# A change to a kernel

A Trainium2 kernel in raw Bass. Each change is traced through the code before it is run; then its result is given, and at the end why.

## The inputs

From the reference program:

~~~python
D_MODEL = 1024
BATCH = 1
SEQ = 256
DEPTH = 2
N_EVEN = (DEPTH + 1) // 2
N_ODD = DEPTH // 2
GLA_HEADS = 4
GLA_DK = 64
GLA_DV = 128
GLA_GATE_RANK = 16
GLA_GATE_TAU = 16.0
GLA_CHUNK = 64
DSA_HEADS = 4
DSA_HEAD_DIM = 128
IDX_HEADS = 8
IDX_DIM = 64
DSA_TOPK = 256
POOL_WINDOWS = (2, 4, 8, 16)
POOL_GROUPS = 4
POOL_CH = 128
SB_HEADS = 4
SB_HEAD_DIM = 128
BLOCK_Q = 128
ROPE_THETA = 10000.0
NORM_EPS = 1e-6
D_FF = ((8 * D_MODEL + 3 * 256 - 1) // (3 * 256)) * 256
AB_SPLITS = (GLA_HEADS * GLA_DK, GLA_HEADS * GLA_DK, GLA_HEADS * GLA_DV, GLA_GATE_RANK,
             GLA_HEADS * GLA_DV,
             DSA_HEADS * DSA_HEAD_DIM, DSA_HEADS * DSA_HEAD_DIM, DSA_HEADS * DSA_HEAD_DIM,
             IDX_HEADS * IDX_DIM, IDX_DIM, IDX_HEADS)
AB_IN = sum(AB_SPLITS)
D_MIX_AB = GLA_HEADS * GLA_DV + DSA_HEADS * DSA_HEAD_DIM
CD_SPLITS = (POOL_GROUPS * POOL_CH, SB_HEADS * SB_HEAD_DIM, SB_HEADS * SB_HEAD_DIM,
             SB_HEADS * SB_HEAD_DIM)
def setup_inputs(seed=0):
    out = dict(first_inputs(seed))
    for name, value in second_inputs(seed + 1).items():
        if name != "x":
            out[name + "_2"] = value
    return out
def setup_inputs(seed=0):
    import zlib
    import numpy as np
    out = dict(_drawn_inputs(seed))
    spreads = {}
    factors = {'gla_gate_b': 8.0,
     'dsa_q_norm': 5.413,
     'dsa_k_norm': 6.76,
     'sb_q_norm': 5.036,
     'sb_k_norm': 4.875,
     'lambda_q1_2': 6.035,
     'lambda_k1_2': 5.227,
     'lambda_q2_2': 2.91,
     'attn_subln_g_2': 4.968,
     'ffn_norm_g_2': 4.506,
     'final_norm_g_2': 2.716}
    for name, (base, spread) in spreads.items():
        noise = np.random.default_rng([zlib.crc32(name.encode()), seed]).standard_normal(out[name].shape)
        drawn = base * np.exp(spread * noise) if base else spread * noise
        out[name] = __import__('jax').numpy.asarray(drawn.astype(out[name].dtype))
    for name, factor in factors.items():
        out[name] = (out[name] * factor).astype(out[name].dtype)
    return out
~~~

## The kernel

This version passes the check below. Parts that the changes do not touch are left out, as marked.

~~~python
import math
import concourse.bass as bass
from concourse import mybir
from concourse.alu_op_type import AluOpType as ALU
F32 = mybir.dt.float32
F32R = mybir.dt.float32r
I32 = mybir.dt.int32
ACT = mybir.ActivationFunctionType
AX = mybir.AxisListType.X
T = 256
M = 16
L = T + M
D = 1024
KC = D // 128
# ... lines 15 to 40 left out
VECS = [
    ("ada_b", 96), ("mix_norm", 16), ("ffn_norm", 16), ("gla_out", 1), ("dsa_q", 1), ("dsa_k", 1),
    ("pool_scale", 4), ("sb_q", 1), ("sb_k", 1), ("mix2", 8), ("subln", 1), ("ffn2", 8),
    ("conv", 12), ("lam", 4),
]
def offsets(table):
    at, out = 0, {}
    for name, n in table:
        out[name] = (at, n)
        at += n
    return out, at
# ... lines 52 to 72 left out
LOADS += ["sq", ("ada", 1, 4), ("ada", 1, 5), "sk", "su", ("ada", 1, 6), ("ada", 1, 7), "sv", ("ada", 1, 8), ("ada", 1, 9)]
# ... lines 74 to 82 left out
ADA_AT = {x: n for n, x in enumerate(ADAS)}
SPLIT = ("q2", "k2", "v2", "cx", "cc", "cb")
SPLIT_UNITS = [(name, z) for name in SPLIT for z in range(4)]
SPLIT_AT = {x: n for n, x in enumerate(SPLIT_UNITS)}
NSPLIT = 6
# ... lines 88 to 94 stand in the diff
def ffn_units():
    out = []
    for i in range(12):
        if i < 11:
            out += [("up", i, j, u) for j in range(2) for u in range(2)]
# ... lines 100 to 104 left out
def sa_done(layer, part):
    return 2 * layer + part + 2
class Use:
    def __init__(self, t, full, n, taken, before, done):
        self.t, self.full, self.n, self.taken, self.before, self.done = t, full, n, taken, before, done
    def v(self, *shape):
        a = self.t[:, 0:math.prod(shape)]
        if len(shape) == 1:
            return a
        if len(shape) == 2:
            return a.rearrange("p (a b) -> p a b", b=shape[1])
        return a.rearrange("p (a b c) -> p a b c", b=shape[1], c=shape[2])
class Banks:
    def __init__(self, nc):
        self.t = [nc.alloc_psum_tensor(f"P{i}", [128, 512], F32) for i in range(NBANK)]
        self.full = [nc.alloc_semaphore(f"full{i}") for i in range(NBANK)]
        self.taken = [nc.alloc_semaphore(f"taken{i}") for i in range(NBANK)]
        self.n_full, self.n_taken = [0] * NBANK, [0] * NBANK
        self.turn, self.held, self.uses = 0, {}, {}
    def take(self, key, takers=1, hold=False):
        while self.turn % NBANK in self.held.values():
            self.turn += 1
        i = self.turn % NBANK
        self.turn += 1
        before = self.n_taken[i]
        self.n_full[i] += 1
        self.n_taken[i] += takers
        if hold:
            self.held[key] = i
        assert key not in self.uses, key
        self.uses[key] = Use(self.t[i], self.full[i], self.n_full[i], self.taken[i], before, self.n_taken[i])
        return self.uses[key]
    def drop(self, key):
        del self.held[key]
    def __getitem__(self, key):
        return self.uses[key]
class Slot:
    def __init__(self, t, sem, n, prev, r=None):
        self.t, self.sem, self.n, self.prev, self.left, self.r = t, sem, n, prev, None, r
    def v(self, a, b):
        return self.t[:, 0:a * b].rearrange("p (a b) -> p a b", b=b)
    def up(self):
        return self.t.rearrange("p (k u f) -> p k u f", k=KC, u=2)
class Ring:
    def __init__(self, nc):
# ... lines 150 to 154 left out
        for j, key in enumerate(LOADS):
# ... lines 156 to 160 left out
class Scratch:
    def __init__(self, t):
        self.t, self.at = t, 0
    def take(self, *shape, at=None):
        n = math.prod(shape)
        o = self.at if at is None else at
        if at is None:
            self.at += n
        a = self.t[:, o:o + n]
        if len(shape) == 1:
            return a
        names = "abcd"[:len(shape)]
        spec = f"p ({' '.join(names)}) -> p {' '.join(names)}"
        return a.rearrange(spec, **{c: s for c, s in zip(names[1:], shape[1:])})
def flat(a):
    return a.rearrange("p a b -> p (a b)")
def bc(ap, *shape):
    return ap.to_broadcast([128, *shape])
SEMS = [
    "first_used", "vecs", "cols_in", "cond_in", "ones_in", "consts", "x", "pos", "narrow", "small", "gup", "later", "poolw", "ex0", "ex1", "ex2", "ex3", "ex4", "last0", "last1", "last2", "last3", "last4", "last5", "lastu0", "lastu1", "out",
    "czeros", "cols", "cond", "ada", "mod", "xr", "sa", "square", "squares", "ln", "rs", "hs", "hn",
# ... lines 182 to 188 stand in the diff
class Kit:
    def __init__(self, nc, A, out):
        sbt = nc.alloc_sbuf_tensor
        self.A, self.out = A, out
        self.sem = {n: nc.alloc_semaphore(n) for n in SEMS}
# ... lines 194 to 198 left out
        self.SA = sbt("SA", [128, 4, 8], F32)
# ... lines 200 to 203 left out
        self.RS = sbt("RS", [128, 4, L + REST], F32)[:, :, 0:L]
# ... lines 205 to 209 left out
        self.HX = self.H[:, :, M:L]
        self.WS = self.HWC[:, KC * L:KC * (L + SMALL)].rearrange("p (k t) -> p k t", k=KC)
        self.CL = self.HWC[:, KC * (L + SMALL):KC * (L + SMALL) + LN]
        self.X = sbt("X", [128, KC, L], F32)
        self.ring = Ring(nc)
        self.banks = Banks(nc)
# ... lines 216 to 220 left out
        self.ffn = []
        for i in (1, 3):
            with nc.sbuf_tensor(f"SCR{i}", [128, 2600], F32) as t:
                with nc.sbuf_tensor(f"SCF{i}", [128, 4096 + 5 * 2048 + 3072], F32R) as r:
                    self.ffn.append(FfnViews(Scratch(t), Scratch(r)))
            if i == 1:
                with nc.sbuf_tensor("SCR2", [128, 21400], F32) as t:
                    self.cd = CdViews(Scratch(t))
# ... lines 229 to 234 left out
        self.COSR, self.SINR, self.RS2 = (self.RS[:, i, :] for i in (1, 2, 3))
# ... lines 236 to 242 left out
        self.first = {x: Slot(t, self.sem[f"ex{i}"], 16, None) for i, (x, t) in enumerate(zip(keys, places))}
        for x, p, i in zip(BESIDE, keys[3:5], (3, 4)):
            self.first[x] = Slot(places[i], self.sem[f"ex{i}"], 32, self.first[p])
# ... lines 246 to 254 left out
    def shift(self, layer, part):
        return self.MOD[:, layer, 24 * part:24 * part + 8]
    def weight_at(self, x, e, i):
        return self.first.get((x, e, i)) or self.ring[x, e, i]
# ... lines 259 to 264 left out
class AbViews:
    def __init__(self, s):
# ... lines 267 to 270 left out
        self.RL = s.take(4, 256, at=s.at)
# ... lines 272 to 275 left out
        self.QA, self.KA = s.take(4, T, at=s.at), s.take(4, T, at=s.at + 1024)
        self.BT = s.take(8, 64)
        self.E1, self.E2, self.E3, self.E4 = (s.take(8, 64) for _ in range(4))
        self.LG1 = s.take(4, 256, at=s.at)
        self.GQ, self.GK = s.take(2, T), s.take(2, T)
        self.VA, self.LG0 = s.take(2, 512, at=s.at), s.take(4, 128, at=s.at + 1024)
# ... lines 282 to 284 left out
        self.S = s.take(3, 2, 128)
# ... lines 286 to 295 left out
        assert s.at <= 21440, s.at
# ... lines 297 to 304 left out
        self.UN = r.take(NU, 2, 1024)
        self.HR = r.take(NHD, 2, T)
        self.HF = s.take(2, T)
        self.SG = s.take(4, T)
class CdViews:
# ... lines 310 to 316 stand in the diff
        self.Z, self.LB, self.AB = s.take(4, 384), s.take(4, 384), s.take(4, 384)
        self.W4 = [self.WA, s.take(4, L), s.take(4, L), s.take(4, L)]
        assert s.at <= 21400, s.at
class DiffViews:
    def __init__(self, t, r, a, p, s, h):
# ... lines 322 to 329 left out
        self.Q, self.K = h[:, 0:4, :], h[:, 4:8, :]
# ... lines 331 to 333 left out
        assert t.at <= 2600 and s.at <= 21440 - 2600 - 6144 - 2 * KC * L, (t.at, s.at)
class ExpertViews:
    def __init__(self, s):
# ... lines 337 to 342 left out
        assert 4 + KC * L <= s.at, s.at
        self.GAIN, self.SEL, self.RQ = s.take(KC), s.take(16), s.take(3, 3)
        assert s.at <= 2432, s.at
        s.at = 2432
        self.EX = [s.take(SLOT, at=s.at), s.take(SLOT, at=s.at + SLOT)]
        o = s.at + 2 * SLOT
        self.OG, self.OGT, self.Y = s.take(3, E_N * 64), s.take(8, L), s.take(2, D)
        assert s.at <= o, s.at
        s.at = o
        self.XF = s.take(2, D, at=s.at)
        self.FT = s.take(3, D)
        self.XG = [s.take(KC, (GATHERS[0][1] - GATHERS[0][0]) * CAP)]
        s.at = 14336
        self.EX.append(s.take(SLOT, at=s.at))
# ... lines 357 to 359 left out
        self.XT = s.take(512, at=s.at)
        self.HD = [s.take(16, CAP), odd]
        self.ss, self.fr = s.take(2, 2), s.take(2, 4)
        assert s.at <= 21440, s.at
def pe_bank(nc, k, key, takers=1, hold=False):
    u = k.banks.take(key, takers, hold)
    if u.before:
        nc.tensor.wait_ge(u.taken, u.before)
    return u
# ... lines 369 to 371 left out
def pe_chunk(nc, k, key, wap, j, h, n, hn=None, busy=0):
    u = pe_bank(nc, k, key)
    pe_busy(nc, k, u, busy)
    for c in range(KC):
        if hn is not None:
            nc.tensor.wait_ge(k.sem["hn"], hn + c + 1)
        ins = nc.tensor.matmul(u.t[:, 0:n], wap[:, c, j * 128:(j + 1) * 128], h[:, c, :], start=c == 0, stop=c == KC - 1)
    ins.then_inc(u.full, 1)
    return u
# ... lines 381 to 383 left out
        ins = nc.tensor.matmul(u.t[0:m, :], h[:, c, r:r + m], wap[:, c, :], start=c == 0, stop=c == KC - 1)
    ins.then_inc(u.full, 1)
    return u
class PeStat:
    def __init__(self, nc, k, name, c0):
        self.nc, self.k, self.name, self.c0, self.n, self.u = nc, k, name, c0, 0, None
    def upto(self, n):
        nc, k, c0 = self.nc, self.k, self.c0
        if self.u is None and n > 0:
            self.u = pe_bank(nc, k, ("rms", self.name), hold=True)
        while self.n < n:
            c = self.n
            nc.tensor.wait_ge(k.sem["square"], SQ[self.name] + c + 1)
            ins = nc.tensor.matmul(self.u.t[:, 0:L - c0], k.cc("ones"), k.H[:, c, c0:L], start=c == 0, stop=c == KC - 1)
            self.n += 1
            if self.n == KC:
                ins.then_inc(self.u.full, 1)
                k.banks.drop(("rms", self.name))
# ... lines 402 to 409 left out
def pe_out_stat(nc, k, name, c0):
    u = pe_bank(nc, k, ("rms", name))
    nc.tensor.wait_ge(k.sem["squares"], 6 * OUT_STATS.index(name) + 6)
    nc.tensor.matmul(u.t[:, 0:L - c0], k.cc("ones"), k.H[:, 0, c0:L], start=True, stop=False)
    nc.tensor.wait_ge(k.sem["square"], SQ[name] + KC)
    nc.tensor.matmul(u.t[:, 0:L - c0], k.cc("ones"), k.H[:, KC - 1, c0:L], start=False, stop=True).then_inc(u.full, 1)
# ... lines 416 to 421 left out
        w.left = (u.full, u.n)
def pe_ab(nc, k):
    pe, s, v, P, ring = nc.tensor, k.sem, k.ab, k.banks, k.ring
# ... lines 425 to 436 left out
        w.left = (u.full, u.n)
# ... lines 438 to 445 left out
    def narrow(half):
        if half == 0:
            pe.wait_ge(s["narrow"], 16)
        for c in range(4 * half, 4 * half + 4):
            pe.wait_ge(s["hn"], HN["mix0"] + c + 1)
# ... lines 451 to 479 left out
        ins = pe.matmul(u.t[:, 256 * i:256 * i + 256], v.G1[0:17, i * 128:(i + 1) * 128], k.GUP[0:17, :], start=True, stop=True)
    ins.then_inc(u.full, 1)
    def chunk(name, j):
        w = ring[name]
        if j == 0:
            pe.wait_ge(w.sem, w.n)
        u = pe_chunk(nc, k, (name, j), w.v(KC, 512), j, k.HX, T)
        if j == 3:
            w.left = (u.full, u.n)
# ... lines 489 to 493 left out
        ins = pe.transpose(u.v(2, 8)[:, i, :], v.IWR[0:8, i * 128:(i + 1) * 128], k.cc("ident")[0:8, 0:8])
# ... lines 495 to 518 left out
    w.left = (u.full, u.n)
# ... lines 520 to 604 left out
    w.left = (u.full, u.n)
# ... lines 606 to 653 left out
    w.left = (bb[3].full, bb[3].n)
# ... lines 655 to 658 left out
    w.left = (u.full, u.n)
    pe_out_stat(nc, k, "ffn0", M)
def flat8(a):
    return a.rearrange("p (a c) d -> p a (c d)", c=4)
def pe_ffn(nc, k, layer):
    pe, s, v, P = nc.tensor, k.sem, k.ffn[layer], k.banks
    left = k.unit_left[layer]
# ... lines 666 to 673 left out
    def alone(ins, n):
        singles[0] += 1
        ins.then_inc(s["unit"], 1)
        left[n] = (s["unit"], layer * 43 + singles[0])
    def gate_up_first():
        uses = [pe_bank(nc, k, ("gu", layer, j)) for j in range(2)]
        units = [unit() for _ in range(4)]
        pe_busy(nc, k, uses[0], 8)
        for c in range(KC):
            pe.wait_ge(s["hh"], 8 * layer + c + 1)
            for n, uh, ul in units:
                o = uses[n // 2].t[:, (n % 2) * T:(n % 2 + 1) * T]
                pe.matmul(o, uh[:, c * 128:(c + 1) * 128], v.HH[:, 0, c, :], start=c == 0 and n % 2 == 0, stop=False, skip_group_check=True)
                pe.matmul(o, ul[:, c * 128:(c + 1) * 128], v.HH[:, 0, c, :], start=False, stop=False, skip_group_check=True)
        for n, uh, ul in units:
            o = uses[n // 2].t[:, (n % 2) * T:(n % 2 + 1) * T]
# ... lines 690 to 695 left out
            else:
                u = uses[n // 2]
                ins.then_inc(u.full, 1)
                left[n] = (u.full, u.n)
    def gate_up(i):
        for j in range(2):
# ... lines 702 to 707 left out
                    pe.matmul(o, wh, v.HH[:, 0, c, :], start=c == 0, stop=False)
                    pe.matmul(o, wh, v.HH[:, 1, c, :], start=False, stop=False)
                    ins = pe.matmul(o, wl, v.HH[:, 0, c, :], start=False, stop=c == KC - 1)
                if z == 0:
                    alone(ins, n)
# ... lines 713 to 719 stand in the diff
            n, uh, ul = unit()
            pe.wait_ge(s["hid"], base_f + f + 1)
            for m in range(8):
                o = bb[m // 2].t[:, (m % 2) * T:(m % 2 + 1) * T]
                wh, wl = uh[:, m * 128:(m + 1) * 128], ul[:, m * 128:(m + 1) * 128]
                pe.matmul(o, wh, v.HR[:, f % NHD, 0, :], start=f == 0 and m % 2 == 0, stop=False, skip_group_check=True)
                pe.matmul(o, wh, v.HR[:, f % NHD, 1, :], start=False, stop=False, skip_group_check=True)
# ... lines 727 to 734 stand in the diff
    gate_up_first()
    for i in range(1, 11):
# ... lines 737 to 758 stand in the diff
        chunk("sk", j)
    chunk("su", 0)
    pe_norm(nc, k, "sk0", v.bufs[0][:, 0, :], "nsq", 9)
    pe_norm(nc, k, "sk1", v.bufs[1][:, 0, :], "nsq", 10)
# ... lines 763 to 765 left out
    for hd in range(4):
        u = pe_bank(nc, k, ("z", hd))
        pe.matmul(u.t[:, 0:256], v.K[:, hd, 0:128], v.Q[:, hd, :], start=True, stop=True)
        pe.matmul(u.t[:, 256:384], v.K[:, hd, 128:256], v.Q[:, hd, 128:256], start=True, stop=True).then_inc(u.full, 1)
    chunk("su", 3)
    w = ring["sv"]
    pe.wait_ge(w.sem, w.n)
    pe_rows(nc, k, ("sv", 0), w.v(KC, 512), k.HX, 0, 128)
    after = k.cc("after")
    for hd in range(4):
        u = pe_bank(nc, k, ("stick", hd))
        pe.wait_ge(s["lsig"], 4 * hd + 4)
# ... lines 778 to 780 left out
    u = pe_rows(nc, k, ("sv", 1), w.v(KC, 512), k.HX, 128, 128)
    w.left = (u.full, u.n)
    for hd in range(4):
        u = pe_bank(nc, k, ("values", hd))
        pe.wait_ge(s["stick"], 2 * hd + 2)
# ... lines 786 to 793 left out
    for g in range(4):
        u = pe_bank(nc, k, ("pooled", g))
        pe.matmul(u.t[:, 0:T], v.PW[:, g, :], v.W4[g][:, g, M:L], start=True, stop=True).then_inc(u.full, 1)
# ... lines 797 to 799 left out
    pe_out_proj(nc, k, "cd", [("cdo", 0), ("cdo", 1)], v.MIX, T)
    pe_out_stat(nc, k, "ffn1", M)
def pe_diff(nc, k):
    pe, s, v, P, ring = nc.tensor, k.sem, k.diff, k.banks, k.ring
# ... lines 804 to 807 left out
    def roots_turned():
        u = pe_bank(nc, k, "rt")
        pe.wait_ge(s["rs"], rms_done("mix2"))
        for i, (r, m) in enumerate(TILES):
# ... lines 812 to 817 left out
    def first():
        uses = [pe_bank(nc, k, ("q2", j)) for j in range(4)]
        P.turn = P.held["ffn", 1, 0]
        for i in range(4):
            P.drop(("ffn", 1, i))
        units = [parts("q2", j) for j in range(4)]
        for c in range(KC):
            pe.wait_ge(s["dhh"], c + 1)
            for u, (uh, ul) in zip(uses, units):
                pe.matmul(u.t[:, 0:L], uh[:, c * 128:(c + 1) * 128], v.HH[:, c, :], start=c == 0, stop=False)
                pe.matmul(u.t[:, 0:L], ul[:, c * 128:(c + 1) * 128], v.HH[:, c, :], start=False, stop=False)
        pe_out_stat(nc, k, "mix2", 0)
        lam()
        for j, (u, (uh, ul)) in enumerate(zip(uses, units)):
            for c in range(KC):
                if j == 0:
                    pe.wait_ge(s["dhl"], c + 1)
                ins = pe.matmul(u.t[:, 0:L], uh[:, c * 128:(c + 1) * 128], v.HL[:, c, :], start=False, stop=c == KC - 1)
            ins.then_inc(u.full, 1)
            k.split_left[SPLIT_AT["q2", j]] = (u.full, u.n)
        ring["q2"].left = (u.full, u.n)
    def chunk(name, j):
        u = pe_bank(nc, k, (name, j))
        uh, ul = parts(name, j)
        for c in range(KC):
            wh, wl = uh[:, c * 128:(c + 1) * 128], ul[:, c * 128:(c + 1) * 128]
            pe.matmul(u.t[:, 0:L], wh, v.HH[:, c, :], start=c == 0, stop=False)
            pe.matmul(u.t[:, 0:L], wh, v.HL[:, c, :], start=False, stop=False)
            ins = pe.matmul(u.t[:, 0:L], wl, v.HH[:, c, :], start=False, stop=c == KC - 1)
        ins.then_inc(u.full, 1)
        k.split_left[SPLIT_AT[name, j]] = (u.full, u.n)
        if j == 3:
            ring[name].left = (u.full, u.n)
# ... lines 851 to 948 left out
def pe_experts(nc, k):
    pe, s, v, P, ring = nc.tensor, k.sem, k.ex, k.banks, k.ring
# ... lines 951 to 957 left out
        ins = pe.matmul(u.t[o:o + n, 0:L], k.HWC[:, a:a + n], k.X[:, c, :], start=c < 4, stop=c >= 4)
    ins.then_inc(u.full, 1)
    u = pe_bank(nc, k, ("rms", "ffn2"))
    pe.wait_ge(s["squares"], 6 * OUT_STATS.index("ffn2") + 6)
    for i, (r, m) in enumerate(TILES):
        pe.matmul(u.t[:, i:i + 1], k.HWC[:, r:r + 128], ones[:, 0:1], start=i == 0, stop=False, skip_group_check=True)
    pe.wait_ge(s["square"], SQ["ffn2"] + KC)
    for i, (r, m) in enumerate(TILES):
        ins = pe.matmul(u.t[0:m, i:i + 1], k.H[:, KC - 1, r:r + m], ones[:, 0:1], start=False, stop=True, skip_group_check=True)
# ... lines 967 to 972 left out
        ins = pe.matmul(u.v(3, 16)[0:m, i, :], v.LG[:, r:r + m], v.SEL, start=True, stop=True)
# ... lines 974 to 986 left out
        ins = pe.transpose(u.t[0:16, r:r + m], v.AFF[0:m, i, :], ident[0:m, 0:m])
# ... lines 988 to 993 left out
        ins = pe.transpose(u.v(3, 16)[0:m, i, :], v.WK[0:16, 6 + r:6 + r + m], ident[0:16, 0:16])
# ... lines 995 to 1070 left out
        wg.left = wu.left = (u.full, u.n)
# ... lines 1072 to 1078 left out
    def down(e, i, u):
# ... lines 1080 to 1085 left out
        for c in range(4):
# ... lines 1087 to 1089 left out
            first, end = i == 0 and c == 0, i == 3 and c == 3
# ... lines 1091 to 1161 left out
def act_rms(nc, k, name, ps, n, a):
    i, s, u = RMS_AT[name], k.sem, k.banks["rms", name]
    nc.scalar.wait_ge(u.full, u.n)
    nc.scalar.activation(a, ps, ACT.Ln, bias=k.cc("eps"), scale=1.0 / n).then_inc(s["ln"], 1)
    nc.scalar.wait_ge(s["ln"], 2 * i + 1)
    nc.scalar.activation(a, a, ACT.Exp, scale=-0.5).then_inc(s["ln"], 1)
# ... lines 1168 to 1171 left out
def act_square(nc, k, c0, c, u=None, n=None):
    if u is not None:
        nc.scalar.wait_ge(u.taken, u.done if n is None else n)
    nc.scalar.activation(k.H[:, c, c0:L], k.X[:, c, c0:L], ACT.Square).then_inc(k.sem["square"], 1)
def act_shift(nc, k, name, layer):
    nc.scalar.wait_ge(k.sem["sa"], sa_done(layer, 0))
    for c in range(KC):
        nc.scalar.wait_ge(k.sem["hs"], HS[name] + c + 1)
        h = k.H[:, c, M:L]
        nc.scalar.activation(h, h, ACT.Identity, bias=k.shift(layer, 0)[:, c:c + 1]).then_inc(k.sem["hn"], 1)
def act_ab(nc, k, high):
    act, s, v, P = nc.scalar, k.sem, k.ab, k.banks
# ... lines 1184 to 1192 left out
    for c in range(KC):
        if c % 4 == 0:
            act.wait_ge(s["sa"], 1 + c // 4)
# ... lines 1196 to 1199 left out
        act.activation(h, h, ACT.Identity, bias=k.shift(0, 0)[:, c:c + 1], scale=k.SA[:, 0, c:c + 1]).then_inc(s["hn"], 1)
# ... lines 1201 to 1208 left out
    act.activation(v.GT, v.GT, ACT.Exp, scale=-1.0).then_inc(s["gate_a"], 1)
    act.wait_ge(s["gate_a"], 1)
    act.activation(v.GT, v.GT, ACT.Ln, bias=k.cc("one")).then_inc(s["gate_a"], 1)
# ... lines 1212 to 1220 left out
    def chunk(name, j, dst, scale=1.0):
        act_out(nc, P[name, j], dst, P[name, j].t[:, 0:T], scale=scale)
# ... lines 1223 to 1229 left out
    act.activation(v.E2, v.E1, ACT.Exp, scale=-1.0).then_inc(s["decay_a"], 1)
# ... lines 1231 to 1241 left out
    def relu(i, grp):
        nk = 128 * (i + 1)
        turn = {(1, 0): 0, (1, 1): 1, (0, 0): 2, (0, 1): 3}[i, grp]
        act.wait_ge(s["score"], (0, 5, 9, 13)[turn]) if turn else act.wait_ge(P["decay"].full, P["decay"].n)
# ... lines 1246 to 1313 left out
class ActHigh:
    def __init__(self, nc, k, layer):
        self.nc, self.k, self.layer, self.n = nc, k, layer, 0
    def upto(self, n):
        nc, k, layer = self.nc, self.k, self.layer
        v = k.ffn[layer]
        while self.n < min(n, NUNIT):
            kind, i, j, z = UNITS[self.n]
            w, o = k.ring[kind, layer, i], v.UN[:, self.n % NU, 0, :]
            if (j, z) == (0, 0):
                nc.scalar.wait_ge(w.sem, w.n)
            if self.n >= NU:
                nc.scalar.wait_ge(*k.unit_left[layer][self.n - NU])
            if kind == "up":
                nc.scalar.activation(o.rearrange("p (k n) -> p k n", k=KC), w.up()[:, :, z, j * 128:(j + 1) * 128],
                                     ACT.Copy).then_inc(k.sem["hi"], 1)
            else:
                nc.scalar.activation(o, w.v(2, 1024)[:, j, :], ACT.Copy).then_inc(k.sem["hi"], 1)
            self.n += 1
class ActSplit:
    def __init__(self, nc, k):
        self.nc, self.k, self.n = nc, k, 0
    def upto(self, n):
        nc, k = self.nc, self.k
        while self.n < n:
            name, z = SPLIT_UNITS[self.n]
            w = k.ring[name]
            if z == 0:
                nc.scalar.wait_ge(w.sem, w.n)
            if self.n >= NSPLIT:
                nc.scalar.wait_ge(*k.split_left[self.n - NSPLIT])
            nc.scalar.activation(k.split_hi[self.n % NSPLIT], w.t[:, z * 1024:(z + 1) * 1024], ACT.Copy).then_inc(k.sem["split_hi"], 1)
            self.n += 1
def act_ffn(nc, k, layer, high, split):
    act, s, v, P = nc.scalar, k.sem, k.ffn[layer], k.banks
    name = ("ffn0", "ffn1")[layer]
    act.wait_ge(s["sa"], sa_done(layer, 1))
    act_stat(nc, k, name, M)
    for c in range(KC):
        act.wait_ge(s["hs"], HS[name] + c + 1)
        act.activation(v.HH[:, 0, c, :], k.H[:, c, M:L], ACT.Identity, bias=k.shift(layer, 1)[:, c:c + 1]).then_inc(s["hh"], 1)
    act_table(nc, SET_SILU)
    used = 0
    for i in range(12):
# ... lines 1358 to 1371 left out
        if i:
            for j in range(2):
                high.upto(used + 1)
                used += 1
                if i < 11 or j == 0:
                    high.upto(used + NU - 1)
                if i == 11 and j == 1:
                    if layer:
# ... lines 1380 to 1388 stand in the diff
        u = P["ffn", 1, c // 2]
        act.wait_ge(u.taken, u.done - 1 + c % 2)
        act.activation(v.HH[:, c, :], k.X[:, c, :], ACT.Copy, scale=k.vv("mix2", c, c + 1)).then_inc(s["dhh"], 1)
    for c in range(KC + 2):
        if c < KC:
            gained(c)
        if c >= 2:
            act_square(nc, k, 0, c - 2)
def act_cd(nc, k, high):
    act, s, v, P = nc.scalar, k.sem, k.cd, k.banks
    act_stat(nc, k, "mix1", M)
    act_shift(nc, k, "mix1", 1)
    def chunk(name, j, dst):
        act_out(nc, P[name, j], dst, P[name, j].t[:, 0:T])
# ... lines 1403 to 1410 stand in the diff
    act_head(nc, k, "sq0", v.bufs[0])
    act_head(nc, k, "sq1", v.bufs[1])
    for j in range(1, 4):
        chunk("sk", j, v.K[:, j, :])
    act.wait_ge(P["sk", 3].taken, P["sk", 3].done)
# ... lines 1416 to 1419 left out
    chunk("su", 0, v.U[:, 0, M:L])
    act_head(nc, k, "sk0", v.bufs[0])
    act_head(nc, k, "sk1", v.bufs[1])
    chunk("su", 1, v.U[:, 1, M:L])
    chunk("su", 2, v.U[:, 2, M:L])
    for hd in range(4):
        u = P["z", hd]
        act.wait_ge(u.full, u.n)
        act.activation(v.Z[:, hd, :], u.t[:, 0:384], ACT.Copy, scale=128.0 ** -0.5).then_inc(s["sabs"], 1)
        act.activation(v.AB[:, hd, :], u.t[:, 0:384], ACT.Abs, scale=128.0 ** -0.5).then_inc(u.taken, 1)
        act.wait_ge(u.taken, u.done)
        act.activation(v.AB[:, hd, :], v.AB[:, hd, :], ACT.Exp, scale=-1.0).then_inc(s["sabs"], 1)
        act.wait_ge(s["sabs"], 3 * hd + 2)
        act.activation(v.AB[:, hd, :], v.AB[:, hd, :], ACT.Ln, bias=k.cc("one")).then_inc(s["sabs"], 1)
    chunk("su", 3, v.U[:, 3, M:L])
    act_out(nc, P["sv", 0], v.V[:, 0, :], P["sv", 0].t[:, :])
    for hd in range(4):
        u = P["stick", hd]
        act.wait_ge(u.taken, u.done)
        act.activation(v.LB[:, hd, :], v.LB[:, hd, :], ACT.Exp).then_inc(s["sexp"], 1)
# ... lines 1440 to 1442 left out
    for g in range(4):
        act_out(nc, P["pooled", g], v.MIX[:, g, :], P["pooled", g].t[:, 0:T], scale=k.vv("pool_scale", g, g + 1))
    high.upto(NU)
    for c in range(KC):
        act_square(nc, k, M, c, P["cd", "out", c])
def act_diff(nc, k, split):
    act, s, v, P = nc.scalar, k.sem, k.diff, k.banks
    act_stat(nc, k, "mix2", 0)
    act_out(nc, P["lam"], v.LM[:, 2:4], P["lam"].t[:, 0:2], ACT.Exp)
    def chunk(name, j, dst):
        act_out(nc, P[name, j], dst, P[name, j].t[:, 0:L])
    def rows(i):
        r, m = TILES[i]
        act_out(nc, P["v2", i], v.V[0:m, i, :], P["v2", i].t[0:m, :], scale=v.RT[0:m, i:i + 1])
    def attend(hd):
        if hd >= 2:
            t = P["turn", hd - 2, 2]
            act.wait_ge(t.full, t.n)
        for i, (r, m) in enumerate(TILES):
# ... lines 1462 to 1489 left out
    act.activation(v.RT[:, 0:2], u.t[:, 0:2], ACT.Copy).then_inc(s["rooted_t"], 1)
    act.activation(v.RT[0:16, 2:3], u.t[0:16, 2:3], ACT.Copy).then_inc(u.taken, 1)
# ... lines 1492 to 1529 left out
def act_experts(nc, k):
    act, s, v, P = nc.scalar, k.sem, k.ex, k.banks
# ... lines 1532 to 1539 left out
    def turn_tokens(i):
        m = TILES[i][1]
        for half in range(2):
            act_out(nc, P["tokens", i, half], v.FT[0:m, i, half * 512:half * 512 + 512], P["tokens", i, half].t[0:m, :],
                    scale=roots[0:m, i:i + 1])
# ... lines 1545 to 1558 left out
    for e in range(E_N):
# ... lines 1560 to 1578 left out
        act.activation(v.Y[r:r + CAP, g % 2, 0:512], u.t[0:CAP, :], ACT.Copy).then_inc(u.taken, 1)
# ... lines 1580 to 1583 left out
    def root(i):
        a = v.fr[:, i, 1:2]
        act.wait_ge(s["fin_rs"], 5 * i + 1)
        act.activation(a, v.fr[:, i, 0:1], ACT.Ln, bias=k.cc("eps"), scale=1.0 / D).then_inc(s["fin_root"], 1)
        act.wait_ge(s["fin_root"], 2 * i + 1)
        act.activation(a, a, ACT.Exp, scale=-0.5).then_inc(s["fin_root"], 1)
    def final(i):
# ... lines 1591 to 1593 left out
        act.activation(x, x, ACT.Identity, scale=v.fr[:, i, 3:4]).then_inc(s["final_a"], 1)
# ... lines 1595 to 1610 left out
def dve_rms_begin(nc, k, name, ps, n, r, v, a):
    i, s, u = RMS_AT[name], k.sem, k.banks["rms", name]
# ... lines 1613 to 1616 left out
def dve_rms_end(nc, k, name, r, v, a):
    i, s, u = RMS_AT[name], k.sem, k.banks["rms", name]
# ... lines 1619 to 1652 left out
    layer, i = ADAS[n]
# ... lines 1654 to 1661 left out
def dve_mod(nc, k, n):
    layer, i = ADAS[n]
# ... lines 1664 to 1666 left out
    k.ring["ada", layer, i].left = (k.sem["mod"], n + 1)
# ... lines 1668 to 1672 left out
def dve_adjusted(nc, k, layer, part):
    nc.vector.wait_ge(k.sem["mod"], max(ADA_AT[layer, 6 * part + 2], ADA_AT[layer, 6 * part + 3]) + 1)
    w = k.vv("ffn_norm" if part else "mix_norm", layer * 8, layer * 8 + 8)
    nc.vector.scalar_tensor_tensor(out=k.SA[:, 2 * layer + part, :], in0=k.MOD[:, layer, 24 * part + 8:24 * part + 16], scalar=1.0,
                                   in1=w, op0=ALU.add, op1=ALU.mult).then_inc(k.sem["sa"], 1)
    nc.vector.wait_ge(k.sem["sa"], sa_done(layer, part))
# ... lines 1679 to 1683 left out
def dve_normed(nc, k, name, c0, weight):
    nc.vector.wait_ge(k.sem["rs"], rms_done(name))
    for c in range(KC):
        nc.vector.scalar_tensor_tensor(out=k.H[:, c, c0:L], in0=k.X[:, c, c0:L], scalar=weight[:, c:c + 1], in1=k.RS[:, 0, 0:L - c0],
                                       op0=ALU.mult, op1=ALU.mult).then_inc(k.sem["hn"], 1)
# ... lines 1689 to 1694 left out
def dve_squares(nc, k, stat, c, c0):
    s, done = k.sem, 6 * OUT_STATS.index(stat)
    nc.vector.wait_ge(s["square"], SQ[stat] + c)
    if c > 2:
        nc.vector.wait_ge(s["squares"], done + c - 2)
    nc.vector.tensor_tensor(k.H[:, 0, c0:L], k.H[:, 0, c0:L], k.H[:, c - 1, c0:L], ALU.add).then_inc(s["squares"], 1)
# ... lines 1701 to 1707 left out
def dve_ab(nc, k, low):
    dve, s, v, P = nc.vector, k.sem, k.ab, k.banks
# ... lines 1710 to 1743 left out
    def adjusted(h):
# ... lines 1745 to 1747 left out
        dve.scalar_tensor_tensor(out=k.SA[:, 0, a:b], in0=k.MOD[:, 0, 8 + a:8 + b], scalar=1.0, in1=k.vv("mix_norm", a, b),
                                 op0=ALU.add, op1=ALU.mult).then_inc(s["sa"], 1)
    def by_roots(h):
        for c in range(4 * h, 4 * h + 4):
            dve.tensor_tensor(k.H[:, c, M:L], k.X[:, c, M:L], k.RS[:, 0, 0:T], ALU.mult).then_inc(s["xr"], 1)
# ... lines 1753 to 1800 left out
    at = [0]
    def score(i, grp):
# ... lines 1803 to 1806 left out
        for j in range(2):
            for par in range(2):
# ... lines 1809 to 1816 left out
                else:
                    dve.wait_ge(s["score"], at[0])
# ... lines 1819 to 1848 left out
    dve.wait_ge(s["score"], at[0])
# ... lines 1850 to 1858 left out
    dve.wait_ge(s["score"], at[0])
# ... lines 1860 to 1888 left out
class DveLow:
    def __init__(self, nc, k, layer):
        self.nc, self.k, self.layer, self.n = nc, k, layer, 0
    def upto(self, n):
        nc, k, layer = self.nc, self.k, self.layer
        v = k.ffn[layer]
        while self.n < min(n, NUNIT):
            kind, i, j, z = UNITS[self.n]
            w, hi, lo = k.ring[kind, layer, i], v.UN[:, self.n % NU, 0, :], v.UN[:, self.n % NU, 1, :]
            nc.vector.wait_ge(k.sem["hi"], layer * NUNIT + self.n + 1)
            if kind == "up":
                hi, lo = (x.rearrange("p (k n) -> p k n", k=KC) for x in (hi, lo))
                nc.vector.tensor_tensor(lo, w.up()[:, :, z, j * 128:(j + 1) * 128], hi.bitcast(F32), ALU.subtract).then_inc(k.sem["lo"], 1)
            else:
                nc.vector.tensor_tensor(lo, w.v(2, 1024)[:, j, :], hi.bitcast(F32), ALU.subtract).then_inc(k.sem["lo"], 1)
            self.n += 1
            w.left = (k.sem["lo"], layer * NUNIT + self.n)
class DveSplit:
    def __init__(self, nc, k):
        self.nc, self.k, self.n = nc, k, 0
    def upto(self, n):
        nc, k = self.nc, self.k
        while self.n < n:
            name, z = SPLIT_UNITS[self.n]
            w, a, b = k.ring[name], z * 1024, (z + 1) * 1024
            nc.vector.wait_ge(k.sem["split_hi"], self.n + 1)
            nc.vector.tensor_tensor(w.r[:, a:b], w.t[:, a:b], k.split_hi[self.n % NSPLIT].bitcast(F32),
                                    ALU.subtract).then_inc(k.sem["split_lo"], 1)
            self.n += 1
def dve_ffn(nc, k, layer, low, split):
    dve, s, v, P = nc.vector, k.sem, k.ffn[layer], k.banks
    name = ("ffn0", "ffn1")[layer]
    dve_adjusted(nc, k, layer, 1)
    dve_stat(nc, k, name, M)
    sa, sb = k.SA[:, 2 * layer + 1, :], k.shift(layer, 1)
    dve.wait_ge(s["rs"], rms_done(name))
    for c in range(KC):
        dve.scalar_tensor_tensor(out=k.H[:, c, M:L], in0=k.X[:, c, M:L], scalar=sa[:, c:c + 1], in1=k.RS[:, 0, 0:T],
                                 op0=ALU.mult, op1=ALU.mult).then_inc(s["hs"], 1)
    for c in range(KC):
        dve.wait_ge(s["hh"], 8 * layer + c + 1)
        dve.scalar_tensor_tensor(out=v.HH[:, 1, c, :], in0=k.H[:, c, M:L], scalar=sb[:, c:c + 1],
# ... lines 1931 to 1934 left out
    for i in range(12):
# ... lines 1936 to 1955 left out
                used += 1
                if i < 11 or j == 0:
                    low.upto(used + NU - 1)
        if i < 11 and extra and i % 2:
            dve_ada(nc, k, *extra.pop(0))
# ... lines 1961 to 1966 stand in the diff
        u = P["ffn", layer, c // 2]
        if c % 2 == 0:
            dve.wait_ge(u.full, u.n)
# ... lines 1970 to 1978 stand in the diff
    dve_heads(nc, k, "sq", v.bufs, Qf, k.vv("sb_q"))
    dve_heads(nc, k, "sk", v.bufs, Kf, k.vv("sb_k"))
    dve_ada(nc, k, 1, 6, 7)
    for hd in range(4):
        dve.wait_ge(s["sabs"], 3 * hd + 3)
        dve.scalar_tensor_tensor(out=v.LB[:, hd, :], in0=v.Z[:, hd, :], scalar=0.0, in1=v.AB[:, hd, :], op0=ALU.min,
                                 op1=ALU.subtract).then_inc(s["lsig"], 1)
        dve.wait_ge(s["lsig"], 4 * hd + 1)
        dve.tensor_tensor(v.Z[:, hd, :], v.LB[:, hd, :], v.Z[:, hd, :], ALU.subtract).then_inc(s["lsig"], 1)
        dve.wait_ge(s["lsig"], 4 * hd + 2)
        for a in (0, 256):
            dve.tensor_tensor(v.Z[:, hd, a:a + 128], v.Z[:, hd, a:a + 128], smask, ALU.mult).then_inc(s["lsig"], 1)
    for hd in range(4):
        u = P["stick", hd]
        dve.wait_ge(u.full, u.n)
        dve.tensor_tensor(v.LB[:, hd, :], u.t[:, 0:384], v.LB[:, hd, :], ALU.add).then_inc(u.taken, 1)
        dve.wait_ge(s["sexp"], hd + 1)
        for a in (0, 256):
            dve.tensor_tensor(v.LB[:, hd, a:a + 128], v.LB[:, hd, a:a + 128], smask, ALU.mult).then_inc(s["stick"], 1)
    dve.wait_ge(s["later"], 16)
    dve.wait_ge(s["pzero"], 4)
# ... lines 2000 to 2003 left out
    for g in range(4):
# ... lines 2005 to 2007 left out
        dve.tensor_tensor(v.W4[g][:, g:4, M:L], prev[:, g:4, M:L], prev[:, g:4, M - o:L - o], ALU.add).then_inc(s["pool"], 1)
        prev = v.W4[g]
    dve.wait_ge(s["pool"], 4)
    for g in range(4):
        x = v.W4[g][:, g, M:L]
        dve.tensor_tensor(x, x, rc[:, g, :], ALU.mult).then_inc(s["pool"], 1)
        dve.wait_ge(s["pool"], 2 * g + 5)
        dve.tensor_tensor(x, x, v.U[:, g, M:L], ALU.subtract).then_inc(s["pool"], 1)
# ... lines 2016 to 2018 left out
    dve_out_proj(nc, k, "cd", T, M, k.gate(1, 0), "ffn1")
def dve_diff(nc, k, split):
    dve, s, v, P = nc.vector, k.sem, k.diff, k.banks
    LM = v.LM
    def low(c):
        u = P["ffn", 1, c // 2]
        dve.wait_ge(u.taken, u.done - 1 + c % 2)
        dve.wait_ge(s["dhh"], c + 1)
        dve.scalar_tensor_tensor(out=v.HL[:, c, :], in0=k.X[:, c, :], scalar=k.vv("mix2", c, c + 1), in1=v.HH[:, c, :].bitcast(F32),
# ... lines 2028 to 2038 left out
    dve.wait_ge(s["rs"], rms_done("mix2"))
# ... lines 2040 to 2100 left out
    def convolve(j):
# ... lines 2102 to 2109 left out
        dve.tensor_tensor(v.CX[:, j, :], v.CX[:, j, :], k.RS[:, 0, :], ALU.mult).then_inc(s["conv"], 1)
# ... lines 2111 to 2158 left out
def dve_experts(nc, k):
    dve, s, v, P = nc.vector, k.sem, k.ex, k.banks
# ... lines 2161 to 2167 left out
    dve.wait_ge(s["rs"], rms_done("ffn2"))
# ... lines 2169 to 2318 left out
def pool_ab(nc, k):
    pool, s, v, P = nc.gpsimd, k.sem, k.ab, k.banks
# ... lines 2321 to 2348 left out
def pool_cd(nc, k):
    pool, s, v, P = nc.gpsimd, k.sem, k.cd, k.banks
    pool.wait_ge(P["rms", "mix1"].full, P["rms", "mix1"].n)
    pool.memset(v.U[:, :, 0:M], 0.0).then_inc(s["uzero"], 1)
    for x in v.W4:
        pool.memset(x[:, :, 0:M], 0.0).then_inc(s["pzero"], 1)
def pool_diff(nc, k):
    pool, s, v, P = nc.gpsimd, k.sem, k.diff, k.banks
# ... lines 2357 to 2369 left out
def pool_experts(nc, k):
    pool, s, v, P = nc.gpsimd, k.sem, k.ex, k.banks
    pool.wait_ge(P["rms", "ffn2"].full, P["rms", "ffn2"].n)
# ... lines 2373 to 2390 left out
def sp_weight(nc, k, key, src):
    w = k.ring[key]
    if w.prev is not None:
        nc.sync.wait_ge(*w.prev.left)
    nc.sync.dma_start(w.t[:, 0:src.shape[1]], src).then_inc(w.sem, 16)
def sync_program(nc, k):
    sp, s, A, P = nc.sync, k.sem, k.A, k.banks
# ... lines 2398 to 2400 left out
    def ffn(layer):
# ... lines 2402 to 2410 left out
    sp.dma_start(k.X[:, :, :], A["xt"].rearrange("p (k t) -> p k t", k=KC)).then_inc(s["x"], 16)
# ... lines 2412 to 2441 left out
    sp.dma_start(k.cd.PW, A["pool_w"].rearrange("g c d -> c g d")).then_inc(s["poolw"], 16)
# ... lines 2443 to 2460 left out
    first = list(k.first.items())
# ... lines 2462 to 2472 left out
    for i, tiles in enumerate((QUARTERS[0:2], QUARTERS[2:4])):
        for q in range(4):
            for x, e, j in tiles:
# ... lines 2476 to 2478 left out
                else:
                    sp.wait_ge(*w.prev.left)
                a, b = SLOT // 4 * q, SLOT // 4 * (q + 1)
                sp.dma_start(w.t[:, a:b], A[names[x]][e, j][:, a:b]).then_inc(w.sem, 16)
    for e in range(E_N):
        if e:
            for i in range(4):
                for x in "gu":
                    if (x, e, i) in BESIDE:
                        w = k.first[x, e, i]
                        sp.wait_ge(*w.prev.left)
# ... lines 2490 to 2492 left out
        if e == 2:
            sp.wait_ge(*k.first["g", 1, 3].left)
            sp.dma_start(k.CB[:, :], A["fin"].broadcast_to([128, D])).then_inc(s["fin_in"], 16)
        if e == E_N - 1:
            w = k.ring["u", e, 3]
            sp.wait_ge(*w.prev.left)
# ... lines 2499 to 2504 left out
    for i, n, first in ((2, 2, 0), (3, 4, 2)):
        w = k.ring["d", E_N - 1, i]
        sp.wait_ge(*w.prev.left)
        for c in range(n):
            a, b = SLOT // n * c, SLOT // n * (c + 1)
            sp.dma_start(w.t[:, a:b], A["w_down_2"][E_N - 1, i][:, a:b]).then_inc(s[f"last{first + c}"], 16)
# ... lines 2511 to 2628 left out
~~~

## The check

Each version is built for the chip and then run in the instruction-level simulator with its race detector on. The run must end, and the outputs must be finite and agree with the reference within bounds. A version can fail by a data race, a semaphore race, a deadlock, NaN or inf, wrong values, a read of memory that it has not written, or a refusal by the build. The simulator fills memory that was never written with NaN and refuses most reads of bytes that still belong to an earlier tile. The race detector takes semaphore waits and drains, with what follows from them, as order. Queue order serves between TensorE's matmuls and transposes, except in the row-tile case below; on another engine it does not order a compute instruction's write after an earlier compute instruction's read, whatever the distance. It also counts as data races, when nothing orders them, two engines on one PSUM bank and 32-partition quadrant, reads included; two matmuls from different row tiles of one tiling mode into one bank and quadrant; and two Pool instructions in which different Q7 cores both read or both write the same 16 partitions, the cores being counted from each operand's start partition. A wait on an engine's compute instruction covers its earlier compute instructions. Most reads of SBUF or PSUM bytes last written under another tensor's name are refused, padding included.

## Change 1, to the kernel above

~~~diff
--- before.py
+++ after.py
@@ -88,7 +88,7 @@
 RMS = ["mix0", "dq0", "dq1", "go0", "go1", "dk0", "dk1", "ffn0", "mix1", "sq0", "sq1", "sk0", "sk1", "ffn1", "mix2"]
 RMS += ["sl0", "sl1", "sl2", "sl3", "ffn2"]
 RMS_AT = {x: n for n, x in enumerate(RMS)}
-OUT_STATS = ["ffn0", "ffn1", "mix2", "ffn2"]
+OUT_STATS = ["ffn0", "mix1", "ffn1", "mix2", "ffn2"]
 SQ = {"mix0": 0, "ffn0": 8, "mix1": 16, "ffn1": 24, "mix2": 32, "ffn2": 40}
 HS = {"ffn0": 0, "mix1": 8, "ffn1": 16}
 HN = {"mix0": 0, "mix1": 8}
@@ -182,7 +182,7 @@
     "angle", "trig", "g1one", "iwt", "gate_a", "gate_d", "decay_a", "decay_d", "cosm", "rope", "qeke", "kdqd", "atzero", "at", "relu", "score",
     "topk", "state", "ot", "nsq", "norm", "logit", "soft", "softmax", "silu_g", "mix",
     "hh", "hl", "hi", "lo", "unit", "silu", "hidhi", "hid",
-    "uzero", "sabs", "sexp", "lsig", "stick", "pzero", "pool",
+    "xa", "sqb", "uzero", "sabs", "sexp", "lsig", "stick", "pzero", "pool",
     "split_hi", "split_lo", "dhh", "dhl", "rooted", "rooted_t", "cxs", "lam_d", "lam_a", "dcos", "drope", "amax", "aexp", "asoft", "osq", "osub", "onorm", "czero", "conv",
     "routed", "sel", "wkzero", "rscaled", "rmax", "rexp", "raff", "rtop", "rmask", "rank", "onehot", "ogzero", "og", "yzero", "esilu", "edown", "fin_in", "fin_sq", "fin_rs", "fin_root", "weighed", "final_d", "final_a",
 ]
@@ -310,7 +310,9 @@
     def __init__(self, s):
         self.MIX = s.take(KC, T)
         self.PW = s.take(4, 128)
+        self.XA = s.take(KC, T + 1, at=2600)
         self.bufs = [s.take(4, 512), s.take(4, 512)]
+        self.QB = s.take(4, 1, at=4096 + 2600 - 4)
         self.Q, self.K = s.take(4, T), s.take(4, T)
         self.V = s.take(2, 512)
         self.U, self.WA = s.take(4, L), s.take(4, L)
@@ -713,7 +715,6 @@
             ins.then_inc(u.full, 1)
             left[n] = (u.full, u.n)
     bb = [pe_bank(nc, k, ("ffn", layer, i), takers=2, hold=True) for i in range(4)]
-    stat = PeStat(nc, k, "mix1", M)
     def down(i):
         for j in range(2):
             f = 2 * i + j
@@ -727,8 +728,6 @@
                 ins = pe.matmul(o, wl, v.HR[:, f % NHD, 0, :], start=False, stop=f == 21, skip_group_check=True)
                 if f == 21 and m % 2:
                     ins.then_inc(bb[m // 2].full, 1)
-                    if layer == 0:
-                        stat.upto(m - 1)
             if f < 21:
                 alone(ins, n)
                 k.down_at[layer, f] = left[n][1]
@@ -737,22 +736,33 @@
         gate_up(i)
         down(i - 1)
     down(10)
-    if layer == 0:
-        for i in range(4):
-            P.drop(("ffn", layer, i))
-        stat.upto(KC)
 def pe_cd(nc, k):
     pe, s, v, P, ring = nc.tensor, k.sem, k.cd, k.banks, k.ring
     def chunk(name, j, hn=None):
         w = ring[name]
         if j == 0:
             pe.wait_ge(w.sem, w.n)
-        u = pe_chunk(nc, k, (name, j), w.v(KC, 512), j, k.HX, T, hn, 8 if hn else 0)
+        u = pe_chunk(nc, k, (name, j), w.v(KC, 512), j, k.HX, T, hn)
         if j == 3:
             w.left = (u.full, u.n)
-    for j in range(4):
-        chunk("sq", j, HN["mix1"] if j == 0 else None)
-    chunk("sk", 0)
+    def first():
+        uses = [pe_bank(nc, k, ("sq", j), takers=2) for j in range(4)]
+        P.turn = P.held["ffn", 0, 0]
+        for i in range(4):
+            P.drop(("ffn", 0, i))
+        w = ring["sq"]
+        pe.wait_ge(w.sem, w.n)
+        for c in range(KC):
+            pe.wait_ge(s["xa"], c + 2)
+            for j, u in enumerate(uses):
+                ins = pe.matmul(u.t[:, 0:T + 1], w.v(KC, 512)[:, c, j * 128:(j + 1) * 128], v.XA[:, c, :], start=c == 0, stop=c == KC - 1)
+                if c == KC - 1:
+                    ins.then_inc(u.full, 1)
+            if c == 2:
+                pe_out_stat(nc, k, "mix1", M)
+        w.left = (uses[3].full, uses[3].n)
+    first()
+    chunk("sk", 0, HN["mix1"])
     pe_norm(nc, k, "sq0", v.bufs[0][:, 0, :], "nsq", 7)
     pe_norm(nc, k, "sq1", v.bufs[1][:, 0, :], "nsq", 8)
     for j in range(1, 4):
@@ -1380,9 +1390,16 @@
                         split.upto(NSPLIT)
                         act_gained(nc, k)
                     else:
-                        for c in range(KC):
-                            u = P["ffn", layer, c // 2]
-                            act_square(nc, k, M, c, u, u.done - 1 + c % 2)
+                        act_scaled(nc, k)
+def act_scaled(nc, k):
+    act, s, v, P = nc.scalar, k.sem, k.cd, k.banks
+    act.wait_ge(s["sa"], sa_done(1, 0))
+    act.activation(v.XA[:, :, T:T + 1], k.shift(1, 0).rearrange("p (a b) -> p a b", b=1), ACT.Copy).then_inc(s["xa"], 1)
+    for c in range(KC):
+        u = P["ffn", 0, c // 2]
+        act.wait_ge(u.taken, u.done - 1 + c % 2)
+        act.activation(v.XA[:, c, 0:T], k.X[:, c, M:L], ACT.Copy, scale=k.SA[:, 2, c:c + 1]).then_inc(s["xa"], 1)
+        act_square(nc, k, M, c)
 def act_gained(nc, k):
     act, s, v, P = nc.scalar, k.sem, k.diff, k.banks
     def gained(c):
@@ -1403,8 +1420,12 @@
     def square(buf, src):
         act.activation(v.bufs[buf][:, 0, :], src, ACT.Square).then_inc(s["nsq"], 1)
     for j in range(4):
-        chunk("sq", j, v.Q[:, j, :])
-    act.wait_ge(P["sq", 3].taken, P["sq", 3].done)
+        u = P["sq", j]
+        act.wait_ge(u.full, u.n)
+        act.activation(v.QB[:, j, :], u.t[:, T:T + 1], ACT.Copy).then_inc(u.taken, 1)
+        act.wait_ge(u.taken, u.done)
+        act.activation(v.Q[:, j, :], v.Q[:, j, :], ACT.Identity, bias=v.QB[:, j, :]).then_inc(s["sqb"], 1)
+    act.wait_ge(s["sqb"], 4)
     square(0, flat(v.Q)[:, 0:512])
     square(1, flat(v.Q)[:, 512:1024])
     chunk("sk", 0, v.K[:, 0, :])
@@ -1961,6 +1982,8 @@
             dve_ada(nc, k, *extra.pop(0))
     if layer:
         split.upto(NSPLIT)
+    else:
+        dve_adjusted(nc, k, 1, 0)
     gate = k.gate(layer, 1)
     dve.wait_ge(s["mod"], ADA_AT[layer, 11] + 1)
     for c in range(KC):
@@ -1970,9 +1993,14 @@
         dve_residual(nc, k, u, u.t[:, (c % 2) * T:(c % 2 + 1) * T], c, M, gate)
 def dve_cd(nc, k, low):
     dve, s, v, P = nc.vector, k.sem, k.cd, k.banks
+    for c in range(2, KC):
+        dve_squares(nc, k, "mix1", c, M)
     dve_stat(nc, k, "mix1", M)
-    dve_adjusted(nc, k, 1, 0)
     dve_scaled(nc, k, "mix1", k.SA[:, 2, :])
+    for j in range(4):
+        u = P["sq", j]
+        dve.wait_ge(u.full, u.n)
+        dve.tensor_tensor(v.Q[:, j, :], u.t[:, 0:T], k.RS[:, 0, 0:T], ALU.mult).then_inc(u.taken, 1)
     Qf, Kf = flat(v.Q), flat(v.K)
     smask = k.cc("smask")
     dve_ada(nc, k, 1, 4, 5)
~~~

### Trace

1. Diff, hunk by hunk.
- `OUT_STATS` gains "mix1" at index 1, which moves the `squares` bases of ffn1, mix2 and ffn2.
- `SEMS` gains `xa` and `sqb`.
- `CdViews` gains `XA` (8 x 257 at 2600) and `QB` (4 x 1 at 6692), both placed with `at=`.
- `pe_ffn` loses the mix1 `PeStat` and the bank drops of layer 0.
- `pe_cd` gets `first()`: four "sq" banks with takers=2, columns 0:257, and `pe_out_stat` after c == 2. The `hn` wait moves to "sk" 0.
- `act_scaled` replaces the squares loop: it writes XA, then the squares in H.
- `act_cd`: QB copied from PSUM column 256, then a bias added to Q, with semaphore `sqb`.
- `dve_ffn`: `dve_adjusted(1, 0)` comes earlier.
- `dve_cd`: six `dve_squares`, then Q written from the "sq" banks times RS.

2. Do the `squares` counts agree? `for c in range(2, KC)` gives c=2..7, six increments. Bases become ffn0 0, mix1 6, ffn1 12, mix2 18, ffn2 24. `pe_out_stat` for mix1 waits for 12. At c=2 the wait is square >= 18, at c=7 square >= 23 and squares >= 11. H[0] then holds the sum of the squares of chunks 0..6, and H[7] is added by the second matmul after square >= 24. All users index by name, so this closes.

3. Can `first()` deadlock? At c=0 PE waits for xa >= 2: the shift column is 1 and chunk 0 is 2. At c=2 it waits for xa >= 4, at c=7 for xa >= 9, and ACT makes 1+8 = 9 increments. After c=2, PE waits for squares 12 and square 24. ACT's chunks wait only for `sa` and the residual's `taken`, and DVE's residual waits only for `mod` and the ffn banks' `full`. Neither waits for the "sq" banks before those squares exist, so no cycle forms.

4. Banks. Four ffn banks are held, so the four "sq" uses take the other four of eight. `P.turn = P.held["ffn", 0, 0]` then sends the rms use to the first ffn bank. `pe_bank` waits there for its `before`, the residual's full taken count, so this matmul follows the evacuation. Each "sq" output is 257 columns, 1028 bytes, inside one 2 KiB bank. Start is at c=0 only, and the banks differ, so the interleaved groups keep their bits.

5. `sa`. `sa_done(1, 0)` = 4. DVE makes two increments for layer 0 part 0, one for part 1 (3), then the moved one (4). The moved call precedes the residual with no printed ada work between it and its old place, so the mod values it waits for are still supplied by earlier work. ACT waits for 4 before reading SA and the shift.

6. XA's bytes. MIX is 2048 and PW 512, so `s.at` is 2560. XA covers 2600..4656. The ffn scratch is 2600 floats followed by the F32R tensor, whose first 4096 are presumably HH, 2600..6696. ACT writes the shift column after the last gate-up result has reached it, so PE's HH reads are past. The chunk writes follow `taken` of the ffn banks. XA's readers read bytes written under SCR2: c=0 reads columns 0:257, with 256 from the `xa` increment 1. This closes.

7. QB's bytes. bufs[0] is 2560..4608 and bufs[1] is 4608..6656. Q is taken next, 6656..7680. QB is at 4096+2600-4 = 6692, four floats, 6692..6696. Is that outside Q? No: 6692-6656 = 36, so QB is exactly Q[:, 0, 36:40]. For j=0, DVE writes `v.Q[:, 0, :]`, 6656..6912, and ACT writes `v.QB[:, 0, :]` at 6692. Both wait only for `u.full`. DVE's write has no wait on ACT's copy. ACT's `act.wait_ge(u.taken, u.done)` comes after its own QB write. Nothing orders the two writes. The values also suffer: ACT's bias pass over Q head 0 reads and rewrites its own bias location, and columns 36..39 are mixed up with the biases.

8. PSUM reads of the "sq" banks. ACT: `act.wait_ge(u.full, u.n)`, then reads `u.t[:, T:T + 1]`. DVE: `dve.wait_ge(u.full, u.n)`, then reads `u.t[:, 0:T]`. These are the same bank and all four quadrants, on two engines. Does an earlier wait order them? For j=0, ACT has waited in `act_shift` for hs up to 16, raised by `dve_scaled`, but DVE's Q product comes after those increments. DVE waits for rs and `full`, neither of which follows ACT's QB copy. `taken` gets one increment from each side, and only ACT waits for 2, afterwards. So the pair is unordered in both directions for j=0. For j=3, ACT has waited for taken of j=2, which covers DVE's work only through its j=2 product, so the j=3 pair is unordered as well. The Trainium skill's PSUM page states that ScalarE and VectorE reads of one bank and quadrant at once raise a collision, disjoint columns included, and that the semaphore guard must be by bank and quadrant. The check counts reads included.

9. Remaining places. `w.left` for "sq" is the last bank's `full`, completed after the others in PE order. bufs[0] is overwritten by `square` after sqb 4, so after PE's XA reads. DVE's `dve_scaled` overwrites H after the rms bank is full, which follows PE's reads of H[0] and H[7]. The "sk" 0 chunk waits for `hn` 1..8. The new operands are SBUF or PSUM on ACT and DVE with F32, which are legal.

10. Weighing. The run has no visible cycle, and no build rule is met. The unordered ACT and DVE reads of one "sq" bank, and the unordered writes of QB[0] and Q[:, 0, 36:40], exist on every schedule. They arise at the first "sq" evacuation, long before any output comparison. Wrong values from the overlap would be second. The forecast is a data race, a PSUM bank conflict among them.

Verdict before the run: it fails with a data race (chance of passing: 3 in 100).

### Result

The version failed with a data race.

~~~text
PsumBankConflict: PSUM bank conflict (core 0): Activation READ(P4) and the earlier DVE READ(P4) both use PSUM bank 4, partitions 0-31, and nothing orders them: the earlier instruction is DVE instruction #427 and engine Activation is only synchronized with DVE instructions through #426.
Prior Instruction I-10292 : DVE TensorTensor wait:S[full4]>=17 out=[dt.float32@SCR2_set+6656:[[21400, 128], [1, 256]]] in=[dt.float32@P4_set:[[512, 128], [1, 256]], dt.float32@RS_set:[[1480, 128], [1, 256]]] op=AluOpType.mult  update:S[taken4]++1
Current Instruction I-8558 : ACT Activation wait:S[full4]>=17 out=[dt.float32@SCR2_set+6692:[[21400, 128], [1, 1]]] in=[dt.float32@P4_set+256:[[512, 128], [1, 1]], 0, 1, 0] func=ActivationFunctionType.Copy  update:S[taken4]++1
~~~

## Trying a fix

Step 8 found it: the message's DVE #427 is the `Q` product for j=0, and ACT, synchronized only through #426, reads P4 column 256 on the same `full4` >= 17. Step 7's overlap shows too: ACT writes +6692 inside DVE's +6656, 256 columns.

~~~diff
--- before.py
+++ after.py
@@ -313,5 +313,4 @@
         self.XA = s.take(KC, T + 1, at=2600)
         self.bufs = [s.take(4, 512), s.take(4, 512)]
-        self.QB = s.take(4, 1, at=4096 + 2600 - 4)
         self.Q, self.K = s.take(4, T), s.take(4, T)
         self.V = s.take(2, 512)
@@ -319,4 +318,5 @@
         self.Z, self.LB, self.AB = s.take(4, 384), s.take(4, 384), s.take(4, 384)
         self.W4 = [self.WA, s.take(4, L), s.take(4, L), s.take(4, L)]
+        self.QB = s.take(4, 1)
         assert s.at <= 21400, s.at
 class DiffViews:
@@ -1422,5 +1422,5 @@
     for j in range(4):
         u = P["sq", j]
-        act.wait_ge(u.full, u.n)
+        act.wait_ge(u.taken, u.done - 1)
         act.activation(v.QB[:, j, :], u.t[:, T:T + 1], ACT.Copy).then_inc(u.taken, 1)
         act.wait_ge(u.taken, u.done)
~~~

For each of the four banks ACT now waits for DVE's `taken` increment, which follows `full`; its own increment is the second, so the count stays exact and DVE waits for nothing new. `QB` gets 19776..19780, apart from `Q` and inside 21400. Those bytes held `HR` before, whose PE reads precede the "sq" `full`. A later fault hidden by the early stop is the remaining risk. Chance of passing: 86 in 100.

The patched version passed the check.

The run confirms that the new place for `QB` and the new wait together clear the check; neither was run alone, and the patched version was not run on a chip. The wait cures the bank fault, and the new place gives `QB` bytes apart from `Q`. It gives up only the overlap of ACT's copy with DVE's product on one bank. The forecast's placing of `HR` under 19776 rests partly on left-out lines. The printed lines show no other place to mend.

## Why change 1 failed

The deciding rule is the check's own: two engines on one PSUM bank and quadrant need an order, reads included. Before the change ACT alone evacuated the "sq" banks, into Q, so neither fault could arise.

The second fault's rule is that overlapping writes by two engines need an order, and that live values need bytes of their own.

A chip would be harmed if the reads overlap: the Trainium skill's PSUM page measured such ACT and DVE reads raising PSUM_COLLISION and mostly returning wrong data.

The trace in hindsight. Step 8 decided it, and step 7's second fault is absent from the patched version. Step 9 is false in one count: `HN["mix1"]` is 8 and `pe_chunk` waits for `hn + c + 1`, so the "sk" 0 chunk waits for `hn` 9..16, not 1..8; the verdict does not rest on it.

Recounted: QB at 6692 is 36 past Q's start at 6656, XA ends at 2600 + 2056 = 4656, and the mix1 sums need 12 on `squares`.

The patched version's pass also settles, for the simulator, the counts, bank reuse and deadlock doubts of steps 2 to 5. Step 5 rested on left-out ada lines, and step 6 on a presumed HH placement.

To carry over. When a change splits the evacuation of one PSUM bank and quadrant between ACT and DVE, look for waits that, directly or through another engine, put one engine's read after the other's, since a shared wait on the matmul does not order the two reads. Also add up every buffer placed with a hand-written `at=` against its neighbours.
